# A change to a kernel

A Trainium2 kernel in raw Bass. Each change is traced through the code before it is run; then its result is given, and at the end why.

## The inputs

From the reference program:

~~~python
D_MODEL = 1024
BATCH = 1
SEQ = 256
DEPTH = 2
N_A = DEPTH // 2
N_B = DEPTH - N_A
CHUNK = 64
LEFT_CHUNKS = 8
BAND = (LEFT_CHUNKS + 1) * CHUNK
PAD = LEFT_CHUNKS * CHUNK
D_RNN = D_MODEL
LRU_BLOCKS = 8
LRU_BW = D_RNN // LRU_BLOCKS
CONV_W = 4
LRU_C = 8.0
N_HEADS = 16
HEAD_DIM = D_MODEL // N_HEADS
MAX_REL = 2 * CHUNK
MIN_REL = -(CHUNK - 1)
NREL = MAX_REL - MIN_REL + 1
D_FF = 4 * D_MODEL
EPS = 1e-6
DEPTH_2 = 1
MOBA_HEADS = 8
MOBA_HEAD_DIM = 64
MOBA_BLOCK = 256
MOBA_TOPK = 3
MOBA_QCHUNK = 64
SWA_Q_HEADS = 8
SWA_KV_HEADS = 2
SWA_HEAD_DIM = 64
SWA_WINDOW = 128
SWA_BLOCK = 128
MEM_HEADS = 4
MEM_HEAD_DIM = 128
MEM_LEN = 256
NUM_BUCKETS = 32
MAX_EXACT = NUM_BUCKETS // 2
REL_MAX_DISTANCE = 128
N_SELF_HEADS = MOBA_HEADS + SWA_Q_HEADS
FFN_HIDDEN = 2816
CONV_WIDTH = 3
RMS_EPS = 1e-6
MOBA_W = MOBA_HEADS * MOBA_HEAD_DIM
SWA_QW = SWA_Q_HEADS * SWA_HEAD_DIM
SWA_KVW = SWA_KV_HEADS * SWA_HEAD_DIM
MEM_W = MEM_HEADS * MEM_HEAD_DIM
_drawn_inputs = setup_inputs
def setup_inputs(seed=0):
    out = dict(first_inputs(seed))
    for name, value in second_inputs(seed + 1).items():
        if name != "x":
            out[name + "_2"] = value
    return out
def setup_inputs(seed=0):
    import zlib
    import numpy as np
    out = dict(_drawn_inputs(seed))
    spreads = {}
    factors = {'a_b_gate': 8.0,
     'kv_norm': 3.765,
     'k_norm': 8.0,
     'b_norm': 8.0,
     'b_q_norm': 8.0,
     'b_rel_bias': 6.947,
     'norm_ffn_post_2': 7.733,
     'norm_mem_2': 8.0,
     'swa_sinks_2': 33.808,
     'ffn_conv_b_2': 4.705,
     'norm_mix_post_2': 4.293,
     'rel_bias_2': 8.0,
     'w_branch_moba_2': 3.237,
     'w_branch_swa_2': 3.695}
    for name, (base, spread) in spreads.items():
        noise = np.random.default_rng([zlib.crc32(name.encode()), seed]).standard_normal(out[name].shape)
        drawn = base * np.exp(spread * noise) if base else spread * noise
        out[name] = __import__('jax').numpy.asarray(drawn.astype(out[name].dtype))
    for name, factor in factors.items():
        out[name] = (out[name] * factor).astype(out[name].dtype)
    return out
~~~

## The kernel

This version passes the check below. Parts that the changes do not touch are left out, as marked.

~~~python
from contextlib import ExitStack
import numpy as np
import concourse.bass as bass
from concourse import mybir
F32 = mybir.dt.float32
F32R = mybir.dt.float32r
ALU = mybir.AluOpType
ACT = mybir.ActivationFunctionType
AX_X = mybir.AxisListType.X
P = 128
T = 256
TT = T // P
# ... lines 13 to 21 left out
SLOTS = 4
LEAD = 3
# ... lines 24 to 30 left out
U_G2 = [108, 112, 118]
# ... lines 32 to 41 left out
G_QMB, G_KMB, G_QSW, G_KSW, G_QME = 84, 88, 92, 96, 97
# ... lines 43 to 45 left out
def steps_of_units():
    n = []
    for u in range(N_UNITS):
# ... lines 49 to 55 left out
        elif U_QKV <= u < U_G2[0]:
            n.append([2, 2, 2, 2, 1, 1, 2, 2, 2, 2, 2][u - U_QKV])
        elif U_G2[0] <= u < U_OUT2:
# ... lines 59 to 71 left out
B_MEMV, B_VMB, B_VSW = range(3)
# ... lines 73 to 79 left out
DEFERRED = (2, 3, 4, 5)
XN_OF = [2 * (n - sum(d < n for d in DEFERRED)) for n in range(7)]
XT_OF = [n + (n > 0) + sum(d < n for d in DEFERRED) for n in range(7)]
DS_MLP0, DS_KQV, DS_MLP1, DS_FFN, DS_MIX = 0, 2, 4, 6, 8
def bank_of(g):
# ... lines 85 to 91 stand in the diff
        if b <= g < b + 8:
            return (1, 0, 2, 3)[(g - b) % 4]
    return g % 2 if G_G2[0] <= g < G_FFN else g % 4
def ring_of(g):
    if g in (G_BR[0], G_BR[0] + 1, G_BR[1], G_BR[1] + 1):
        return 2
    if g == G_QME + 2:
# ... lines 99 to 102 left out
def bass_blocks(nc, A, out):
# ... lines 104 to 153 left out
    with ctx:
# ... lines 155 to 192 left out
        probT2 = sb("probT2", [P, 2, 3 * P])
        PS = ctx.enter_context(nc.psum_tensor("PS", [P, 8, 512], F32))
        def area(o, n):
            return arena[:, o:o + n]
        S = [2048 * i for i in range(5)]
        XRO = 5 * 2048
        AO = XRO + 2072
        xn = area(S[0], 2048).rearrange("p (t n) -> p t n", t=TT)
        xrec = area(XRO, 8 * 259).rearrange("p (k n) -> p k n", k=8)
        xc = area(S[1], 2048).rearrange("p (k n) -> p k n", k=8)
        gate = area(S[2], 2048).rearrange("p (k n) -> p k n", k=8)
        rg = area(S[3], 2048).rearrange("p (k n) -> p k n", k=8)
        ig = area(S[4], 2048).rearrange("p (k n) -> p k n", k=8)
        av = area(AO, 2048).rearrange("p (k n) -> p k n", k=8)
        sq = area(XRO, 2048).rearrange("p (k n) -> p k n", k=8)
        up = area(S[1], 1024).rearrange("p (b m n) -> p b m n", b=2, m=2)
        kT = area(S[1], 2048).rearrange("p (k n) -> p k n", k=8)
        qT = area(S[2], 2048).rearrange("p (k n) -> p k n", k=8)
        vtok = area(S[3], 2048).rearrange("p (t n) -> p t n", t=TT)
        kqh = [area(S[4] + 1024 * i, 1024).rearrange("p (t n) -> p t n", t=TT) for i in range(2)]
        bias1 = area(XRO, 4096).rearrange("p (h n) -> p h n", h=16)
        prob4 = area(S[0], 1536).rearrange("p (b n) -> p b n", b=4)
        prob_me = area(S[0], 1024).rearrange("p (b n) -> p b n", b=2)
        probT_me = area(S[0] + 1024, 1024).rearrange("p (b n) -> p b n", b=2)
        qT_mb = area(S[1], 1024).rearrange("p (k n) -> p k n", k=4)
        kT_mb = area(S[1] + 1024, 1024).rearrange("p (k n) -> p k n", k=4)
        qT_sw = area(S[2], 1024).rearrange("p (k n) -> p k n", k=4)
# ... lines 220 to 226 stand in the diff
        fu = area(S[1], 4 * 258).rearrange("p (k n) -> p k n", k=4)
        fc = area(S[2], 4 * 256).rearrange("p (k n) -> p k n", k=4)
        gpost = area(S[3], 2048).rearrange("p (t n) -> p t n", t=2)
        junk = area(S[4], 2048).rearrange("p (t n) -> p t n", t=TT)
        rows_in = area(S[1], 512).rearrange("p (k n) -> p k n", k=4)
        erow = area(S[2], 768).rearrange("p (k n) -> p k n", k=2)
        onehot = area(S[3], 384)
        relb = area(S[3] + 512, 16)
# ... lines 235 to 238 left out
        s_evac = sem("group_evac")
        s_bev = sem("token_evac")
# ... lines 241 to 276 left out
        s_S, s_Sfree, s_max, s_exp, s_p, s_pt, s_ptc, s_pv = (
            sem("scores"), sem("scores_read"), sem("row_max"), sem("exps"), sem("probs"),
            sem("probs_transposed"), sem("probsT"), sem("pv"))
        s_ohi, s_olo = sem("attn_hi"), sem("attn_lo")
# ... lines 281 to 299 left out
        def out_of(H):
            return H // 2 if H < 32 else 16 + (H - 32)
# ... lines 302 to 308 left out
        ubr = area(S[2], 1024).rearrange("p (b n) -> p b n", b=4)
        def xnT(bank, k):
            b = bank + 2 * (k // 4)
            return PS[:, b:b + 2, P * (k % 4):P * (k % 4) + P]
        def resT(k):
            b, c = 2 * (k // 4) + k % 2, T * (k // 2 % 2)
# ... lines 315 to 330 stand in the diff
        KV_BANKS = {U_K: (4, 6), U_V: (5, 7), U_K1: (5, 7), U_V1: (4, 6)}
        Q_BANKS = ((4, 0), (6, 1))
        KQT_BANKS = {KQ_K0: (2, 3), KQ_Q0: (2, 3), KQ_Q1: (5, 7), KQ_K1: (5, 7)}
        def pieces(bank0=4):
# ... lines 335 to 389 left out
        def _(pool):
# ... lines 391 to 455 left out
            pool.wait_ge(s_Sfree, 16)
# ... lines 457 to 465 left out
            for b in (1, 2):
                if b == 2:
                    pool.wait_ge(s_pv, 36)
                    for i, name in enumerate(("norm_mix_post_2", "norm_ffn_post_2")):
                        pool.dma_start(gpost[:, i, :], A[name][0].partition_broadcast(P)).then_inc(s_gp, 16)
                for k in range(8):
                    g = G_BR[b] + k
                    pool.wait_ge(s_evac, g + 1)
# ... lines 474 to 482 left out
        def _(act):
# ... lines 484 to 488 left out
            def split(u, it=0, units=0, steps=0, part=None):
                if u is None or u >= N_UNITS:
                    return
                s = u % SLOTS
                act.wait_ge(s_landed[s], it * (16 * units // SLOTS) + LANDED(u))
                if u >= SLOTS:
                    act.wait_ge(s_step, it * steps + AFTER[u - SLOTS])
                if u in U_SWQ:
                    act.activation(swq(whi, s, 0)[0], swq(raw, s, 0)[1], ACT.Copy)
                    act.activation(swq(whi, s, 1)[0], swq(raw, s, 1)[1], ACT.Copy).then_inc(s_hi, 1)
                    return
                if part is not None:
                    c = UNIT // 2 * part
                    ins = act.activation(whi[:, s, c:c + UNIT // 2], raw[:, s, c:c + UNIT // 2], ACT.Copy)
                    if part == 1:
                        ins.then_inc(s_hi, 1)
                    elif u in HALVED:
                        ins.then_inc(s_whh, 1)
                    return
                act.activation(whi[:, s, :], raw[:, s, :], ACT.Copy).then_inc(s_hi, 1)
            def evac(g, step, dst, func=ACT.Copy, scale=1.0):
                act.wait_ge(s_step, step)
                act.activation(dst, PS[:, bank_of(g), 0:T], func, scale=scale).then_inc(s_evac, 1)
            def unit_a(u, g, dsts, func=ACT.Copy, scale=1.0):
# ... lines 513 to 530 left out
            def lift_hi(n, outs, u_last):
                i = 0
                for o, (X, row) in enumerate(outs):
                    if o == 1:
                        act.wait_ge(s_step, AFTER[u_last])
                    for k in range(KT):
# ... lines 537 to 540 left out
                        act.activation(X[:, k, 0, :], resT(k), ACT.Copy,
# ... lines 542 to 548 left out
            def norm_hi(n, outs, bank=0):
                act.wait_ge(s_xnT, XT_OF[n] + 1)
                i = 0
                for X, row in outs:
                    for k in KO:
                        if i >= 2:
                            act.wait_ge(s_xlo, NORM_HI[n] + i - 1)
                        act.activation(X[:, k, 0, :].rearrange("p (t n) -> p t n", t=TT), xnT(bank, k), ACT.Copy,
# ... lines 557 to 564 left out
            def first_half(w, h, done):
                at = slice(UNIT // 2 * h, UNIT // 2 * h + UNIT // 2)
                act.activation(whi[:, w, at], raw[:, w, at], ACT.Copy).then_inc(done, 1)
# ... lines 568 to 574 left out
            act.activation(vecs[:, R_ANORM:R_ANORM + 8], PS[:, 6, 448:456], ACT.Copy).then_inc(s_gain, 1)
            act.wait_ge(s_gain, 1)
            for k in range(KT):
# ... lines 578 to 581 left out
                act.activation(XA[:, k, 0, :], resT(k), ACT.Copy, scale=vecs[:, R_ANORM + k:R_ANORM + k + 1])\
# ... lines 583 to 592 left out
            act.activation(vecs[:, 8:P], PS[:, 6, 8:P], ACT.Copy).then_inc(s_vecs, 1)
# ... lines 594 to 597 left out
            def rec_unit(i):
                u, g = U_REC[i], G_REC[i]
                split(u + LEAD)
                for m, k in enumerate((2 * i, 2 * i + 1)):
                    act.wait_ge(s_step, BEFORE(u) + m + 1)
                    v = PS[:, bank_of(g + m), 0:T]
                    act.activation(xrec[:, k, 3:3 + T], v, ACT.Copy)
                    act.activation(xc[:, k, :], v, ACT.Identity, scale=vecs[:, R_CW + 24 + k:R_CW + 25 + k],
                                   bias=vecs[:, R_CB + k:R_CB + k + 1]).then_inc(s_evac, 1)
            def conv_hi(i):
                for k in (2 * i, 2 * i + 1):
                    act.wait_ge(s_convd, k + 1)
                    act.activation(XB[:, k, 0, :], xc[:, k, :], ACT.Copy).then_inc(s_ch, 1)
# ... lines 611 to 657 left out
            for h in range(2):
                v = gate[:, 4 * h:4 * h + 4, :]
                act.wait_ge(s_evac, G_GATE[2 * h + 1] + 2)
# ... lines 661 to 665 left out
            for k in range(2):
                act.wait_ge(s_y, k + 1)
                act.activation(XA[:, 4 * k:4 * k + 4, 0, :], xc[:, 4 * k:4 * k + 4, :], ACT.Copy).then_inc(s_yh, 1)
# ... lines 669 to 671 left out
            def mlp(layer):
                u0, g0, p0 = mlp_base(layer)
                st0 = BEFORE(u0)
                def hid(j, it=0):
                    act.wait_ge(s_relu, it * 2 + p0 + j + 1)
                    act.activation(XB[:, 2 * (j % 2):2 * (j % 2) + 2, 0, :], up[:, j % 2], ACT.Copy).then_inc(s_hh, 1)
                def low_part(g, dst, step, it=0):
                    act.wait_ge(s_step, it * 6 + step)
                    act.activation(dst, PS[:, bank_of(g), T:2 * T], ACT.Copy).then_inc(s_low, 1)
# ... lines 681 to 708 left out
            def kq_evac(r):
# ... lines 710 to 712 left out
                for j, b in enumerate(KQT_BANKS[r]):
                    act.activation(dst[:, k0 + 2 * j:k0 + 2 * j + 2, :], PS[:, b, :].rearrange("p (k n) -> p k n", k=2),
                                   ACT.Copy, scale=headg[:, isq:isq + 1]).then_inc(s_kqev, 1)
            def values_out(u, c):
                act.wait_ge(s_step, AFTER[u + 1])
                act.activation(vtok[:, 0, 512 * c:512 * c + 512], PS[:, KV_BANKS[u][0], :], ACT.Copy,
# ... lines 719 to 732 left out
            def exps(H):
                pr, _, r = place_of(H)
                act.wait_ge(*((s_Sfree, H + 1) if H < 24 else (s_max, H - 23)))
                if H < 32:
                    act.activation(pr[:, 0:P], pr[:, 0:P], ACT.Exp, scale=-1.0, bias=snmax[:, r, 0:1],
                                   accum_out=ssum[:, r, 0:1])
                    ins = act.activation(pr[:, P:3 * P], pr[:, P:3 * P], ACT.Exp, scale=-1.0, bias=snmax[:, r, 1:2],
                                         accum_out=ssum[:, r, 1:2])
                else:
                    act.wait_ge(s_pt, max(H - 1, 32))
                    for t in range(TT):
                        ins = act.activation(pr[:, T * t:T * t + T], PS[:, score_bank(H), T * t:T * t + T], ACT.Exp,
                                             bias=snmax[:, r, t:t + 1], accum_out=ssum[:, r, t:t + 1])
                if 24 <= H < 32:
                    ins = act.activation(ssink[:, r, :], snmax[:, r, :], ACT.Exp, bias=sinks[:, head_of(H) - 8:head_of(H) - 7])
                ins.then_inc(s_exp, 1)
            def probs_out(H):
# ... lines 750 to 767 stand in the diff
                A, B = 2 * p, 2 * p + 1
                if p == 0:
                    probs_out(A)
                if p < 7:
                    exps(A + 2)
                    if p == 0:
                        probs_out(B)
                    elif p < 4:
                        probs_out(A)
                    exps(B + 2)
# ... lines 778 to 780 left out
                if p:
                    attn_hi(A - 1)
                if p >= 4:
                    probs_out(A)
# ... lines 785 to 792 left out
                if p:
                    probs_out(B)
# ... lines 795 to 805 left out
            attn_hi(15)
# ... lines 807 to 814 left out
            act.activation(rstd_row[:], PS[:, 7, 0:T], ACT.Copy).then_inc(s_row, 1)
            for i in range(2, 11):
                unit_b(U_QKV + i)
            def gates(b, k, H, last):
                if k % 2 == 0:
                    split(U_G2[b] + k // 2 + LEAD)
                if H < last:
                    exps(H + 1)
                if H <= last:
                    probs_out(H)
                act.wait_ge(s_evac, G_G2[b] + k + 1)
                act.activation(g_br[b][:, k, :], g_br[b][:, k, :], ACT.Tanh, scale=0.5).then_inc(s_tanh, 1)
                if H - 1 <= last and k:
                    attn_hi(H - 1)
            def gate_tanh(k):
# ... lines 830 to 850 stand in the diff
            for k in range(8):
                gates(2, k, 32 + k, 35)
            for b in (1, 2):
                for i in range(2):
                    split(U_BR[b] + i + LEAD)
            for k in range(2):
                act.wait_ge(s_sum, 8 + 4 * (k + 1))
                act.activation(XA[:, 4 * k:4 * k + 4, 0, :], merged[:, 4 * k:4 * k + 4, :], ACT.Copy, scale=0.5)\
# ... lines 859 to 881 left out
            act.activation(rstd_row[:], PS[:, 6, 0:T], ACT.Copy).then_inc(s_row, 1)
            def ffn_tap2(g0, e, j):
                for m in range(2):
                    f, c = 2 * e + m, e * 22 + 2 * j + m
                    act.wait_ge(s_evac, g0 + m + 1)
                    act.activation(fc[:, f, :], fu[:, f, 2:2 + T], ACT.Identity, scale=fvec[:, 1, c:c + 1],
                                   bias=fvec[:, 1, 44 + c:45 + c]).then_inc(s_fc, 1)
            for j in range(FFN_STEPS):
# ... lines 890 to 901 left out
                act.activation(XB[:, 2 * (j % 2):2 * (j % 2) + 2, 0, :], fc[:, 0:2, :], ACT.Copy).then_inc(s_fh, 1)
# ... lines 903 to 905 left out
        def _(pe):
            def group(g, slot, m, view, ktiles, X, it=0, groups=0, k0=0, xready=None):
                if g >= ring_of(g):
                    pe.wait_ge(s_evac, it * groups + g - ring_of(g) + 1)
                hi, lo = view(whi, slot), view(wlo, slot)
                for i, k in enumerate(KO if ktiles == KT else range(ktiles)):
                    if xready is not None:
                        pe.wait_ge(s_xlo, xready + i + 1)
                    for w, part in ((hi, 0), (hi, 1), (lo, 0)):
                        ins = pe.matmul(PS[:, bank_of(g), 0:T], w[:, k, P * m:P * m + P], X[:, k0 + k, part, :],
                                        start=(i == 0 and part == 0 and w is hi), stop=(i == ktiles - 1 and w is lo),
                                        skip_group_check=True)
                ins.then_inc(s_step, 1)
            def both_parts(bank, hi, lo, x, opens, closes):
                pe.matmul(PS[:, bank, :].rearrange("p (e n) -> p e n", e=2), hi, x, start=opens, stop=False,
                          skip_group_check=True)
                return pe.matmul(PS[:, bank, 0:T], lo, x[:, 0, :], start=False, stop=closes, skip_group_check=True)
            def group_both(g, slot, m, it, groups):
                pe.wait_ge(s_evac, it * groups + g - ring_of(g) + 1)
                hi, lo = W8(whi, slot), W8(wlo, slot)
                for i, k in enumerate(KO):
                    ins = both_parts(bank_of(g), hi[:, k, P * m:P * m + P], lo[:, k, P * m:P * m + P], XA[:, k],
# ... lines 928 to 931 left out
            def unit_a(u, g, X=XA, xready=None):
                have(u)
                for m in range(2):
                    group(g + m, u % SLOTS, m, W8, KT, X, xready=xready if m == 0 else None)
# ... lines 936 to 941 left out
            def first_up(u, g, n, second_half, both=False):
                have(u)
                for m in range(2):
                    pe.wait_ge(s_evac, g + m - ring_of(g + m) + 1)
                hi, lo = W8(whi, u % SLOTS), W8(wlo, u % SLOTS)
                for k in range(KT):
# ... lines 948 to 950 left out
                    for m in range(2):
                        at = slice(P * m, P * m + P)
                        if both:
                            ins = both_parts(bank_of(g + m), hi[:, k, at], lo[:, k, at], XA[:, k], k == 0, k == KT - 1)
                        else:
                            for w, part in ((hi, 0), (hi, 1), (lo, 0)):
                                ins = pe.matmul(PS[:, bank_of(g + m), 0:T], w[:, k, at], XA[:, k, part, :],
                                                start=(k == 0 and part == 0 and w is hi), stop=(k == KT - 1 and w is lo),
# ... lines 959 to 961 left out
            def tokens(slot, view, ktiles, X, k0, bank, n, first, last, c0=0, width=512, pieces_=False, lift=None,
                       k_from=0):
                hi, lo = view(whi, slot), view(wlo, slot)
                def add(t, c, k, part, w, opens, closes):
                    return pe.matmul(PS[:, bank + n * t + c, 0:width], X[:, k0 + k, part, P * t:P * t + P],
                                     w[:, k, c0 + 512 * c:c0 + 512 * c + width], start=opens, stop=closes,
                                     skip_group_check=True)
                if last and pieces_:
                    for t, c, _ in (pieces() if lift is None else pieces_c()):
                        if lift is not None and (t, c) == (TT - 1, n - 1):
                            res_T(0, lift, 2)
                        for k in range(k_from, ktiles):
                            for part, w in ((0, hi), (0, lo), (1, hi)):
# ... lines 975 to 979 left out
                for k in range(ktiles):
                    for t in range(TT):
                        for part, w in ((0, hi), (0, lo), (1, hi)):
# ... lines 983 to 986 left out
            def layer_b(u, X, bank=4, pieces_=True, ready=None, lift=None):
                for i in range(4):
# ... lines 989 to 991 left out
                    tokens((u + i) % SLOTS, W2, 2, X, 2 * i, bank, 2, i == 0, i == 3, pieces_=pieces_,
# ... lines 993 to 1016 left out
            for u in range(2):
                g = G_REC[u]
                hi, lo = W8(whi, u % SLOTS), W8(wlo, u % SLOTS)
                for k in range(KT):
# ... lines 1021 to 1024 left out
                    for m in range(2):
                        for w, part in ((hi, 0), (hi, 1), (lo, 0)):
                            ins = pe.matmul(PS[:, bank_of(g + m), 0:T], w[:, k, P * m:P * m + P], XA[:, k, part, :],
                                            start=(k == 0 and part == 0 and w is hi), stop=(k == KT - 1 and w is lo),
# ... lines 1029 to 1061 left out
            for i in range(2):
                unit_a(U_MEMK + i, G_MEMK + 2 * i, X=XB, xready=NORM_HI[1] if i == 0 else None)
            for i in range(2):
                have(U_MEMV + i)
                if i == 0:
                    pe.wait_ge(s_evac, G_MEMK + 2)
# ... lines 1068 to 1097 left out
            def half_columns(u, i, X, k):
                t_banks = KV_BANKS[u]
                hi, lo = W4(whi, (u + i) % SLOTS), W4(wlo, (u + i) % SLOTS)
                for t in range(TT):
                    for part_, w in ((0, hi), (0, lo), (1, hi)):
                        ins = pe.matmul(PS[:, t_banks[t], :], X[:, 4 * i + k, part_, P * t:P * t + P], w[:, k, :],
# ... lines 1104 to 1132 left out
            for i in range(4):
                have(U_Q + i)
                hi, lo = W2(whi, (U_Q + i) % SLOTS), W2(wlo, (U_Q + i) % SLOTS)
                for k in range(2):
                    for t in range(TT):
                        for part_, w in ((0, hi), (0, lo), (1, hi)):
# ... lines 1139 to 1150 left out
                    if (i, k) == (1, 3):
                        kq_T(KQ_Q0)
                    ins = half_columns(U_K1, i, XA, k)
                ins.then_inc(s_step, 1)
# ... lines 1155 to 1161 stand in the diff
                        q = (qT if H < 16 else qT_mb if H < 24 else qT_sw)[at:at + 64, n, :]
                        k = kT_sw[at:at + 64, :] if H >= 24 else (kT if H < 16 else kT_mb)[at:at + 64, n, :]
                        if not last:
                            pe.matmul(PS[:, bank, 0:P], q[:, 0:P], k[:, 0:P], start=True, stop=False,
                                      skip_group_check=True)
                        else:
                            pe.matmul(PS[:, bank, P:3 * P], q[:, P:T], k[:, :], start=False, stop=True,
                                      skip_group_check=True).then_inc(s_S, 1)
            def pv_pair(p):
# ... lines 1171 to 1187 stand in the diff
                if H in (32, 33):
                    pe.wait_ge(s_evac, G_BR[0] + H - 25)
                else:
                    pe.wait_ge(s_exp, H - 1)
                for t in range(TT):
                    ins = pe.matmul(PS[:, bank, T * t:T * t + T], qT_me[:, H - 32, P * t:P * t + P],
                                    kT_me[:, H - 32, :], start=(t == 0), stop=(t == 1), skip_group_check=True)
                ins.then_inc(s_S, 1)
            CAUSAL = [0, P, 2 * P]
            FULL = [0, 2 * P, P, 3 * P]
# ... lines 1198 to 1204 stand in the diff
                ins.then_inc(s_pt, 1)
            def pv(H):
                o = out_of(H)
                pe.wait_ge(s_ptc, H + 1)
                pe.wait_ge(s_olo, o - 1)
                pT = place_of(H)[1]
                for j in range(2):
                    ins = pe.matmul(PS[:, out_bank(H), 0:T], v_me[:, j, P * (H - 32):P * (H - 32) + P],
                                    pT[:, T * j:T * j + T], start=(j == 0), stop=(j == 1), skip_group_check=True)
                ins.then_inc(s_pv, 1)
            def part(u, i, k, t, X, opens=False):
                hi, lo = W2(whi, u % SLOTS), W2(wlo, u % SLOTS)
                for part_, w in ((0, hi), (0, lo), (1, hi)):
                    for c in range(2):
                        ins = pe.matmul(PS[:, 4 + 2 * t + c, :], X[:, 2 * i + k, part_, P * t:P * t + P],
# ... lines 1220 to 1222 left out
            def fill(j):
# ... lines 1224 to 1235 left out
                if t == 0:
                    have(U_O + i)
                    pe.wait_ge(s_olo, 2 * i + k + 1)
# ... lines 1239 to 1247 left out
            score_pair(0)
            next_fill(2)
            for p in range(8):
                if p == 3:
                    pe.wait_ge(s_kqev, 8)
                if p < 7:
                    score_pair(p + 1)
# ... lines 1255 to 1258 left out
                if p:
                    pv_pair(p - 1)
                for e in range(2):
# ... lines 1262 to 1264 left out
                    probs_T(2 * p + e)
# ... lines 1266 to 1268 left out
            pv_pair(7)
            next_fill()
            pe.wait_ge(s_olo, 8)
# ... lines 1272 to 1293 left out
            hi, lo = W8(whi, u % SLOTS), W8(wlo, u % SLOTS)
            for t in range(TT):
                for k in range(KT):
                    for part, w in ((0, hi), (0, lo), (1, hi)):
                        ins = pe.matmul(PS[:, 5, P * t:P * t + P], XA[:, k, part, P * t:P * t + P], w[:, k, P:T],
# ... lines 1299 to 1308 stand in the diff
                    score(H + 1)
                u = U_G2[b] + k // 2
                have(u)
                group(G_G2[b] + k, u % SLOTS, k % 2, W8, KT, XA)
                if H <= last:
                    probs_T(H)
                if H - 1 <= last and k:
                    pv(H - 1)
            def branch(b, k):
                u = U_BR[b] + k // 4
                have(u)
                if k == 2 and b < 2:
                    pe.wait_ge(*((s_Sfree, 32) if b == 0 else (s_exp, 36)))
                group(G_BR[b] + k, u % SLOTS, k % 4, W4, 4, XB, k0=4 * (b % 2))
            def gate_group(k):
# ... lines 1324 to 1344 stand in the diff
            for k in range(8):
                gates(2, k, 32 + k, 35)
            pe.wait_ge(s_olo, 20)
            for b in (1, 2):
                for k in range(8):
# ... lines 1350 to 1354 left out
            def out2_piece(i, t, c):
                s = (U_OUT2 + i) % SLOTS
                hi, lo = W2(whi, s), W2(wlo, s)
                for k in range(2):
                    for part_, w in ((0, hi), (0, lo), (1, hi)):
# ... lines 1360 to 1417 left out
        def _(dve):
# ... lines 1419 to 1423 left out
            def split(u, it=0, units=0, part=None):
                if u is None or u >= N_UNITS:
                    return
                s = u % SLOTS
                if part == 0:
                    dve.wait_ge(s_whh, HALVED.index(u) + 1)
                else:
                    dve.wait_ge(s_hi, it * units + u + 1)
                if part is not None:
                    c = slice(UNIT // 2 * part, UNIT // 2 * part + UNIT // 2)
                    ins = dve.tensor_tensor(wlo[:, s, c], raw[:, s, c], whi[:, s, c].bitcast(F32), ALU.subtract)
                    if part == 1:
                        ins.then_inc(s_lo, 1)
                    return
                if u in U_SWQ:
                    for j in range(2):
                        ins = dve.tensor_tensor(swq(wlo, s, j)[0], swq(raw, s, j)[1], swq(whi, s, j)[0].bitcast(F32),
                                                ALU.subtract)
                    ins.then_inc(s_lo, 1)
                    return
                dve.tensor_tensor(wlo[:, s, :], raw[:, s, :], whi[:, s, :].bitcast(F32), ALU.subtract).then_inc(s_lo, 1)
# ... lines 1445 to 1450 left out
            def add_lift(product, u_last, n, outs, late, scale=None):
# ... lines 1452 to 1465 left out
                for o, (X, row) in enumerate(outs):
                    if o == 1:
                        split(late)
                    for k in range(KT):
# ... lines 1470 to 1473 left out
                        dve.scalar_tensor_tensor(X[:, k, 1, :], resT(k), vecs[:, row + k:row + k + 1],
                                                 X[:, k, 0, :].bitcast(F32), ALU.mult, ALU.subtract).then_inc(s_xlo, 1)
                if len(outs) == 1:
                    split(late)
            def norm_lo(n, outs, bank=0, late=None):
                i = NORM_HI[n]
                for o, (X, row) in enumerate(outs):
                    if o == 1:
                        split(late)
                    for k in KO:
                        i += 1
                        dve.wait_ge(s_xhi, i)
                        hi, lo = (X[:, k, j, :].rearrange("p (t n) -> p t n", t=TT) for j in range(2))
                        dve.scalar_tensor_tensor(lo, xnT(bank, k), vecs[:, row + k:row + k + 1], hi.bitcast(F32),
                                                 ALU.mult, ALU.subtract).then_inc(s_xlo, 1)
# ... lines 1489 to 1513 left out
            def first_lo(u, h, ready, done):
                dve.wait_ge(ready, u + 1)
                at = slice(UNIT // 2 * h, UNIT // 2 * h + UNIT // 2)
                dve.tensor_tensor(wlo[:, u, at], raw[:, u, at], whi[:, u, at].bitcast(F32), ALU.subtract).then_inc(done, 1)
            for h, (ready, done) in enumerate(((s_hi0, s_lo0), (s_hi, s_lo))):
# ... lines 1519 to 1521 left out
                for k in range(4 * h, 4 * h + 4):
                    dve.wait_ge(s_xhi, NORM_HI[0] + k + 1)
                    dve.scalar_tensor_tensor(XA[:, k, 1, :], resT(k), vecs[:, R_ANORM + k:R_ANORM + k + 1],
                                             XA[:, k, 0, :].bitcast(F32), ALU.mult, ALU.subtract).then_inc(s_xlo, 1)
# ... lines 1526 to 1547 left out
            def conv(i):
                dve.wait_ge(s_evac, G_REC[i] + 2)
# ... lines 1550 to 1558 left out
            def conv_lo(i):
                for k in (2 * i, 2 * i + 1):
                    dve.wait_ge(s_ch, k + 1)
                    dve.tensor_tensor(XB[:, k, 1, :], xc[:, k, :], XB[:, k, 0, :].bitcast(F32), ALU.subtract)\
# ... lines 1563 to 1579 left out
            def y_lo(k):
                dve.wait_ge(s_yh, k + 1)
                dve.tensor_tensor(XA[:, 4 * k:4 * k + 4, 1, :], xc[:, 4 * k:4 * k + 4, :],
                                  XA[:, 4 * k:4 * k + 4, 0, :].bitcast(F32), ALU.subtract).then_inc(s_yl, 1)
# ... lines 1584 to 1609 left out
            dve.tensor_copy(v_me[:], PS[:, 0:2, :]).then_inc(s_bev, 1)
# ... lines 1611 to 1614 left out
            def mlp(layer):
                u0, g0, p0 = mlp_base(layer)
                def sum_parts(g, dst, it=0):
                    dve.wait_ge(s_low, it * 4 + 2 * p0 + g - g0 + 1)
                    dve.tensor_tensor(dst, PS[:, bank_of(g), 0:T], dst, ALU.add).then_inc(s_evac, 1)
                def relu2(j, g, it=0):
                    dve.wait_ge(s_evac, it * 4 + g + 2)
                    dve.scalar_tensor_tensor(up[:, j % 2], up[:, j % 2], 0.0, up[:, j % 2], ALU.max, ALU.mult)\
                       .then_inc(s_relu, 1)
                def hid_lo(j, it=0):
                    dve.wait_ge(s_hh, it * 2 + p0 + j + 1)
                    k = 2 * (j % 2)
                    dve.tensor_tensor(XB[:, k:k + 2, 1, :], up[:, j % 2], XB[:, k:k + 2, 0, :].bitcast(F32),
                                      ALU.subtract).then_inc(s_hl, 1)
# ... lines 1629 to 1686 left out
            def row_max(H):
                pr, _, r = place_of(H)
                bank = score_bank(H)
                dve.wait_ge(s_S, H + 1)
                if H < 32:
                    if H >= 4:
                        dve.wait_ge(s_pt, H - 3)
                    h = head_of(H)
                    own, both = bias1[:, h, P - 1::-1], bias1[:, h, ::-1]
                    sinking = H >= 24
                    least = smax if sinking else snmax
                    dve.tensor_tensor_reduce(pr[:, 0:P], PS[:, bank, 0:P], own, -1.0, 3.0e38, ALU.add,
                                             ALU.min, least[:, r, 0:1])
                    ins = dve.tensor_tensor_reduce(pr[:, P:3 * P], PS[:, bank, P:3 * P], both, -1.0, 3.0e38,
                                                   ALU.add, ALU.min, least[:, r, 1:2])
                    ins.then_inc(s_Sfree, 1)
                    if sinking:
                        dve.wait_ge(s_Sfree, H + 1)
                        dve.tensor_scalar(snmax[:, r, :], smax[:, r, :], nsinks[:, head_of(H) - 8:head_of(H) - 7], None,
                                          ALU.min).then_inc(s_max, 1)
                else:
                    link(dve.tensor_reduce(smax[:, r, :], PS[:, bank, :].rearrange("p (t n) -> p t n", t=TT), AX_X,
                                           ALU.max))
                    dve.tensor_scalar(snmax[:, r, :], smax[:, r, :], -1.0, None, ALU.mult).then_inc(s_max, 1)
            def norm_probs(H):
                pr, _, r = place_of(H)
                dve.wait_ge(s_exp, H + 1)
                if 24 <= H < 32:
                    link(dve.tensor_tensor(ssum[:, r, :], ssum[:, r, :], ssink[:, r, :], ALU.add))
                link(dve.reciprocal(srec[:, r, :], ssum[:, r, :]))
                w = P if H < 32 else T
                dve.tensor_scalar(pr[:, 0:w], pr[:, 0:w], srec[:, r, 0:1], None, ALU.mult)
                dve.tensor_scalar(pr[:, w:w + T], pr[:, w:w + T], srec[:, r, 1:2], None, ALU.mult).then_inc(s_p, 1)
            def attn_lo(H):
                if not ends_out(H):
                    return
# ... lines 1723 to 1729 stand in the diff
            row_max(0)
            row_max(1)
            norm_probs(0)
            norm_probs(1)
            for p in range(8):
                A, B = 2 * p, 2 * p + 1
                if p < 7:
                    row_max(A + 2)
                    row_max(B + 2)
# ... lines 1739 to 1744 left out
                    norm_probs(A + 2)
                    norm_probs(B + 2)
# ... lines 1747 to 1751 left out
                if p:
                    attn_lo(A - 1)
# ... lines 1754 to 1764 left out
            attn_lo(15)
# ... lines 1766 to 1768 left out
            def rows_out(u, g, dsts, scale=1.0):
                for m, dst in enumerate(dsts):
                    dve.wait_ge(s_step, BEFORE(u) + m + 1)
                    dve.scalar_tensor_tensor(dst, PS[:, bank_of(g + m), 0:T], scale, rstd_row[:], ALU.mult, ALU.mult)\
                       .then_inc(s_evac, 1)
# ... lines 1774 to 1787 left out
            ins.then_inc(s_bev, 1)
# ... lines 1789 to 1792 left out
            for t in range(TT):
                ins = dve.tensor_scalar(v_sw[:, t, :], PS[:, 5, P * t:P * t + P], dsc[:, DS_MIX + t:DS_MIX + t + 1], None,
                                        ALU.mult)
            ins.then_inc(s_bev, 1)
            def gates(b, k, H, last):
                if H <= last:
                    norm_probs(H)
                if H < last:
                    row_max(H + 1)
                if k % 2 == 0:
                    split(U_G2[b] + k // 2 + LEAD)
                dve.wait_ge(s_step, BEFORE(U_G2[b]) + k + 1)
                dve.tensor_tensor(g_br[b][:, k, :], PS[:, bank_of(G_G2[b] + k), 0:T], rstd_row[:], ALU.mult)\
                   .then_inc(s_evac, 1)
                if H - 1 <= last and k:
                    attn_lo(H - 1)
            def branch(b, k):
# ... lines 1810 to 1815 left out
                dve.scalar_tensor_tensor(dst, g_br[b][:, k, :], 1.0, PS[:, bank_of(g), 0:T], ALU.add, ALU.mult)\
                   .then_inc(s_evac, 1)
            def gate_out2(k):
                b = k // 8
                dve.wait_ge(s_step, BEFORE(U_G2[b]) + k % 8 + 1)
                dve.tensor_tensor(g_br[b][:, k % 8, :], PS[:, bank_of(G_G2[b] + k % 8), 0:T], rstd_row[:], ALU.mult)\
                   .then_inc(s_evac, 1)
            def mem_q_out(i, m):
                dve.wait_ge(s_step, BEFORE(U_QKV + 9 + i) + m + 1)
                dve.scalar_tensor_tensor(qT_me[:, 2 * i + m, :], PS[:, bank_of(G_QME + 2 * i + m), 0:T], float(P) ** -0.5,
                                         rstd_row[:], ALU.mult, ALU.mult).then_inc(s_evac, 1)
# ... lines 1827 to 1853 stand in the diff
                if k % 4 == 1:
                    split(U_BR[0] + k // 4 + LEAD)
            row_max(32)
            for k in range(8):
                gates(2, k, 32 + k, 35)
            def merged_lo(k):
                dve.wait_ge(s_mh, k + 1)
                dve.scalar_tensor_tensor(XA[:, 4 * k:4 * k + 4, 1, :], merged[:, 4 * k:4 * k + 4, :], 0.5,
                                         XA[:, 4 * k:4 * k + 4, 0, :].bitcast(F32), ALU.mult, ALU.subtract)\
# ... lines 1863 to 1898 left out
            for k in range(KT):
                dve.wait_ge(s_xhi, NORM_HI[6] + k + 1)
                dve.scalar_tensor_tensor(XA[:, k, 1, :], resT(k), vecs[:, R_FFN + k:R_FFN + k + 1],
                                         XA[:, k, 0, :].bitcast(F32), ALU.mult, ALU.subtract).then_inc(s_xlo, 1)
# ... lines 1903 to 1916 left out
            for j in range(FFN_STEPS):
                u = U_FFN if j == 0 else U_FFN + 2 + 3 * (j - 1)
                for e in range(2):
                    if j == 0 and e == 0:
                        dve.wait_ge(s_row, 2)
                    for m in range(2):
                        g = G_FFN + 4 * j + 2 * e + m
                        dve.wait_ge(s_step, BEFORE(u + e) + m + 1)
                        dve.tensor_tensor(fu[:, 2 * e + m, 2:2 + T], PS[:, bank_of(g), 0:T], rstd_row[:], ALU.mult)\
                           .then_inc(s_evac, 1)
# ... lines 1927 to 1933 left out
                dve.tensor_tensor(XB[:, k:k + 2, 1, :], fc[:, 0:2, :], XB[:, k:k + 2, 0, :].bitcast(F32),
                                  ALU.subtract).then_inc(s_fl, 1)
# ... lines 1936 to 1949 left out
def kernel(**inputs):
# ... lines 1951 to 1955 left out
    arrays, A = {}, {}
    for name in _INS + ['bucket_onehot']:
# ... lines 1958 to 1960 left out
        A[name] = nc.dram_tensor(f"in_{name}", a.shape, _mybir.dt.from_np(a.dtype), kind="ExternalInput").ap()
# ... lines 1962 to 1965 left out
~~~

## The check

Each version is built for the chip and then run in the instruction-level simulator with its race detector on. The run must end, and the outputs must be finite and agree with the reference within bounds. A version can fail by a data race, a semaphore race, a deadlock, NaN or inf, wrong values, a read of memory that it has not written, or a refusal by the build. The simulator fills memory that was never written with NaN and refuses most reads of bytes that still belong to an earlier tile.

## Change 1, to the kernel above

~~~diff
--- before.py
+++ after.py
@@ -85,7 +85,7 @@
     if g in (G_MLP0, G_MLP0 + 1, G_MLP1, G_MLP1 + 1, G_QMB, G_QMB + 1):
         return 4 + 2 * (g % 2)
     if G_QME <= g < G_QME + 4:
-        return (1, 4, 0, 5)[g - G_QME]
+        return (1, 6, 0, 7)[g - G_QME]
     if g in [f + i for f in (G_REC[0], G_FFN) for i in range(2)]:
         return 4 + g % 2
     for b in G_BR:
@@ -220,7 +220,8 @@
         qT_me = area(S[2] + 1024, 1024).rearrange("p (k n) -> p k n", k=4)
         v_mb = area(S[3], 1024).rearrange("p (t n) -> p t n", t=TT)
         kT_sw = area(S[3] + 1024, T)
-        v_sw = area(S[3] + 1536, 256).rearrange("p (t n) -> p t n", t=TT)
+        probT4 = [probT2[:, 0, :], probT2[:, 1, :], area(S[0] + 1536, 384), area(S[3] + 1536, 384)]
+        v_sw = area(S[3] + 1280, 256).rearrange("p (t n) -> p t n", t=TT)
         gA, gB = (area(o, 2048).rearrange("p (k n) -> p k n", k=8) for o in (S[4], XRO))
         g_br = [gA, gB, gA]
         merged = kT
@@ -315,16 +316,22 @@
             return PS[:, b, c:c + T]
         def place_of(H):
             if H < 32:
-                return prob4[:, H % 4, :], probT2[:, H % 2, :], H % 4
+                return prob4[:, H % 4, :], probT4[H % (2 if H < 16 else 4)], H % 4
             return prob_me[:, H % 2, :], probT_me[:, H % 2, :], H % 3
         def head_of(H):
             return H % 16 if H < 24 else 8 + (H - 24) // 2 + 4 * (H % 2)
+        def in_quad(H):
+            return 16 <= H < 32
         def score_bank(H):
-            return 2 + H % 2
+            return 2 + H % (4 if in_quad(H) else 2)
         def pt_bank(H):
-            return 0 if H < 16 else 4 + H % 2
+            return 0 if H < 16 else 6 if in_quad(H) else 4 + H % 2
         def out_bank(H):
-            return 1 if H < 16 else 6 + out_of(H) % 2
+            return 1 if H < 16 else 7 if in_quad(H) else 6 + out_of(H) % 2
+        def out_col(H):
+            return T * (H // 2 % 2) if in_quad(H) else 0
+        def pv_done(H):
+            return H // 4 * 4 + 4 if in_quad(H) else H + 1
         FILLS = [[0, 1], [1, 1], [1, 1], [0, 1], [2, 1], [2, 1], [2, 1], [1, 1]]
         SPLIT_AT = {4: U_V1, 5: U_V1 + 1, 6: U_O}
         HALVED = [u + LEAD for u in (U_K1 + 1, U_V1, U_V1 + 1, U_O, U_O + 1, U_O + 2)]
@@ -750,18 +757,18 @@
                 n = 384 if H < 32 else 512
                 act.wait_ge(s_pt, H + 1)
                 if H >= 2:
-                    act.wait_ge(s_pv, H - 1 if H < 32 else max(H - 1, 32))
+                    act.wait_ge(s_pv, H - 1 if H < 16 else H - 3 if H < 32 else max(H - 1, 32))
                 act.activation(place_of(H)[1][:, 0:n], PS[:, pt_bank(H), 0:n], ACT.Copy).then_inc(s_ptc, 1)
             def attn_hi(H):
                 if not ends_out(H):
                     return
                 o = out_of(H)
-                act.wait_ge(s_pv, H + 1)
+                act.wait_ge(s_pv, pv_done(H))
                 X, k = attn_dst(o)
                 if o >= 8:
                     if (o - 8) % 4 == 0 and o >= 16:
                         act.wait_ge(s_step, AFTER[U_BR[0] + 1])
-                act.activation(X[:, k, 0, :], PS[:, out_bank(H), 0:T], ACT.Copy).then_inc(s_ohi, 1)
+                act.activation(X[:, k, 0, :], PS[:, out_bank(H), out_col(H):out_col(H) + T], ACT.Copy).then_inc(s_ohi, 1)
             exps(0)
             exps(1)
             for p in range(8):
@@ -830,21 +837,23 @@
                 b = k // 8
                 act.wait_ge(s_evac, G_G2[b] + k % 8 + 1)
                 act.activation(g_br[b][:, k % 8, :], g_br[b][:, k % 8, :], ACT.Tanh, scale=0.5).then_inc(s_tanh, 1)
-            exps(16)
-            exps(17)
-            for i in range(8):
-                A, B = 16 + 2 * i, 17 + 2 * i
-                if i < 7:
-                    exps(A + 2)
-                    exps(B + 2)
-                if i:
-                    attn_hi(A - 1)
-                split(U_G2[i // 4] + i % 4 + LEAD)
-                gate_tanh(2 * i)
-                probs_out(A)
-                probs_out(B)
-                gate_tanh(2 * i + 1)
+            for e in range(4):
+                exps(16 + e)
+            for q in range(4):
+                H0 = 16 + 4 * q
+                if q:
+                    attn_hi(H0 - 3)
+                    attn_hi(H0 - 1)
+                for e in range(4):
+                    if e % 2 == 0:
+                        i = 2 * q + e // 2
+                        split(U_G2[i // 4] + i % 4 + LEAD)
+                    gate_tanh(4 * q + e)
+                    probs_out(H0 + e)
+                    if q < 3:
+                        exps(H0 + 4 + e)
             split(U_BR[0] + LEAD)
+            attn_hi(29)
             attn_hi(31)
             split(U_BR[0] + 1 + LEAD)
             exps(32)
@@ -1155,7 +1164,7 @@
             def score_pair(p):
                 A, B = 2 * p, 2 * p + 1
                 if p:
-                    pe.wait_ge(s_Sfree, A)
+                    pe.wait_ge(s_Sfree, A if A < 16 else A // 4 * 4)
                 for last in range(2):
                     for H in (A, B):
                         at, bank, n = 64 * (H % 2), score_bank(H), H // 2 if H < 16 else H // 2 % 4
@@ -1171,17 +1180,18 @@
                 A, B = 2 * p, 2 * p + 1
                 pe.wait_ge(s_ptc, B + 1)
                 if p:
-                    pe.wait_ge(s_olo, p if p < 8 else p - 1)
+                    pe.wait_ge(s_olo, p if p < 8 else p // 2 * 2)
                 for last in range(2):
                     for H in (A, B):
                         lo, pT = 64 * (H % 2), place_of(H)[1]
                         c = 64 * H if H < 16 else 64 * (H - 16) if H < 24 else lo
                         v = (vtok if H < 16 else v_mb if H < 24 else v_sw)[:, last, c:c + 64]
+                        oc = out_col(H)
                         if not last:
-                            pe.matmul(PS[lo:lo + 64, out_bank(H), 0:T], v, pT[:, 0:T], start=True, stop=False,
+                            pe.matmul(PS[lo:lo + 64, out_bank(H), oc:oc + T], v, pT[:, 0:T], start=True, stop=False,
                                       skip_group_check=True)
                         else:
-                            pe.matmul(PS[lo:lo + 64, out_bank(H), P:T], v, pT[:, T:T + P], start=False, stop=True,
+                            pe.matmul(PS[lo:lo + 64, out_bank(H), oc + P:oc + T], v, pT[:, T:T + P], start=False, stop=True,
                                       skip_group_check=True).then_inc(s_pv, 1)
             def score(H):
                 bank = score_bank(H)
@@ -1198,7 +1208,7 @@
             def probs_T(H):
                 pe.wait_ge(s_p, H + 1)
                 if H >= 1:
-                    pe.wait_ge(s_ptc, H if H < 16 else H - 1)
+                    pe.wait_ge(s_ptc, H if H < 32 else H - 1)
                 at = CAUSAL if H < 32 else FULL
                 for i, c in enumerate(at):
                     ins = pe.transpose(PS[:, pt_bank(H), P * i:P * i + P], place_of(H)[0][:, c:c + P], ident[:])
@@ -1299,10 +1309,12 @@
                                         start=(t == 0 and k == 0 and part == 0 and w is hi),
                                         stop=(t == 1 and k == KT - 1 and part == 1), skip_group_check=True)
             ins.then_inc(s_step, 1)
+            pe.wait_ge(s_bev, B_VMB + 1)
             unit_a(U_QKV + 9, G_QME)
             pe.wait_ge(s_evac, G_KSW)
-            score_pair(8)
             pe.wait_ge(s_bev, B_VSW + 1)
+            for p in (8, 9):
+                score_pair(p)
             unit_a(U_QKV + 10, G_QME + 2)
             def gates(b, k, H, last):
                 if H < last:
@@ -1324,21 +1336,22 @@
                 u = U_G2[k // 8] + k % 8 // 2
                 have(u)
                 group(G_G2[k // 8] + k % 8, u % SLOTS, k % 2, W8, KT, XA)
-            for i in range(8):
-                A, B = 16 + 2 * i, 17 + 2 * i
-                if i < 7:
-                    score_pair(9 + i)
-                if i:
-                    pv_pair(7 + i)
-                gate_group(2 * i)
-                if i == 0:
-                    pe.wait_ge(s_evac, G_QME + 4)
-                probs_T(A)
-                probs_T(B)
-                gate_group(2 * i + 1)
+            for q in range(4):
+                if q < 3:
+                    for p in (10 + 2 * q, 11 + 2 * q):
+                        score_pair(p)
+                if q:
+                    for p in (6 + 2 * q, 7 + 2 * q):
+                        pv_pair(p)
+                for e in range(4):
+                    gate_group(4 * q + e)
+                    if (q, e) == (0, 0):
+                        pe.wait_ge(s_evac, G_QME + 4)
+                    probs_T(16 + 4 * q + e)
             pe.wait_ge(s_olo, 12)
             branch(0, 0)
-            pv_pair(15)
+            for p in (14, 15):
+                pv_pair(p)
             for k in range(1, 8):
                 branch(0, k)
             score(32)
@@ -1723,7 +1736,8 @@
                 o = out_of(H)
                 dve.wait_ge(s_ohi, o + 1)
                 X, k = attn_dst(o)
-                dve.tensor_tensor(X[:, k, 1, :], PS[:, out_bank(H), 0:T], X[:, k, 0, :].bitcast(F32), ALU.subtract)\
+                dve.tensor_tensor(X[:, k, 1, :], PS[:, out_bank(H), out_col(H):out_col(H) + T], X[:, k, 0, :].bitcast(F32),
+                                  ALU.subtract)\
                    .then_inc(s_olo, 1)
             kq_scale(KQ_Q1)
             dve.wait_ge(s_b1, 1)
@@ -1827,27 +1841,32 @@
             mem_q_out(0, 0)
             mem_q_out(0, 1)
             dve.wait_ge(s_b2, 2)
-            row_max(16)
-            row_max(17)
+            for e in range(4):
+                row_max(16 + e)
             split(U_QKV + 9 + LEAD)
             mem_q_out(1, 0)
             norm_probs(16)
             norm_probs(17)
             mem_q_out(1, 1)
+            norm_probs(18)
             split(U_QKV + 10 + LEAD)
-            for i in range(8):
-                A, B = 16 + 2 * i, 17 + 2 * i
-                if i < 7:
-                    row_max(A + 2)
-                    row_max(B + 2)
-                    norm_probs(A + 2)
-                    norm_probs(B + 2)
-                if i:
-                    attn_lo(A - 1)
-                gate_out2(2 * i)
-                split(U_G2[i // 4] + i % 4 + LEAD)
-                gate_out2(2 * i + 1)
+            for q in range(4):
+                H0 = 16 + 4 * q
+                norm_probs(H0 + 3)
+                if q:
+                    attn_lo(H0 - 3)
+                    attn_lo(H0 - 1)
+                for e in range(4):
+                    gate_out2(4 * q + e)
+                    if e % 2 == 0:
+                        i = 2 * q + e // 2
+                        split(U_G2[i // 4] + i % 4 + LEAD)
+                    if q < 3:
+                        if e:
+                            norm_probs(H0 + 3 + e)
+                        row_max(H0 + 4 + e)
             branch(0, 0)
+            attn_lo(29)
             attn_lo(31)
             for k in range(1, 8):
                 branch(0, k)
~~~

### Trace

1. The diff, hunk by hunk.
 - `bank_of`: memory-query groups G_QME..+3 (97..100) go to PSUM banks 1, 6, 0, 7.
 - Arena: `probT4` adds two buffers, S[0]+1536 and S[3]+1536, 384 columns each. `v_sw` moves to S[3]+1280.
 - Helpers: for heads 16..31, scores use banks 2..5, transposes bank 6, and outputs bank 7 in two column halves (`out_col`). `pv_done` is added.
 - ACT: new `s_pv` counts in `probs_out` and `attn_hi`; the loop runs over quads of four heads.
 - PE: new counts in `score_pair`, `pv_pair` and `probs_T`; a new `s_bev` wait; a quad loop.
 - DVE: `attn_lo` reads `out_col`; a quad loop.

2. Arena space. `prob4` covers S[0] 0..1536, so `probT4[2]` is at 1536..1920, inside the 2048. In S[3], `v_mb` is 0..1024, `kT_sw` 1024..1280, `v_sw` 1280..1536 and `probT4[3]` 1536..1920: all disjoint.
 Later users: `probT_me` slot 1 covers S[0] 1536..2048 and is written by `probs_out(33)` after `s_pv` 32. `gpost` over S[3] waits for `s_pv` 36. Both follow the last read by pv of head 31. Each new buffer is written by `probs_out` before PE's `s_ptc` wait lets it be read.

3. Reuse of `probT4`. Does `s_pv >= H - 3` suffice at H=16? It gives 13, yet slot 0 was last used by head 14. ACT has already run `attn_hi(15)`, which waits `pv_done(15)` = 16, so heads 14 and 15 are finished. For H=20 the wait is 17, so head 16, the slot's last user, is done. This closes.

4. Score banks. `score_pair(8)` and `(9)` wait `s_Sfree` 16. Banks 2 and 3 last held groups 94 and 95, covered by `s_evac` 96. Bank 5 held the v_sw product, covered by `s_bev` B_VSW+1. The last printed use of bank 4 is group 84, covered by the same evac count. Pairs 10 and 11 wait `20//4*4` = 20, so `row_max` 16..19 has read banks 2..5. Pairs 14 and 15 wait 28.
 After the quads, `branch(0, 2)` waits `s_Sfree` 32 before writing bank 2, which also frees bank 4 for `probs_T(32)`.

5. Transpose bank 6. Group 98 lies there. PE waits `s_evac` G_QME+4 before `probs_T(16)`. Each later `probs_T(H)` waits `s_ptc >= H`, so the previous head has been copied out. `pv(32)` writes bank 6 after `s_ptc` 33. Closed.
 The left-out lines hide which banks the v_mb product takes; the new wait on B_VMB+1 precedes group 98 whichever they are.

6. Deadlock check.
 - First quad: PE issues pairs 10 and 11, then gate group 0, then `probs_T(16)`. DVE does `norm_probs(19)`, `gate_out2(0)`, the split, then `row_max(20)`, which waits `s_pt` 17, met by `probs_T(16)`. ACT does the split, `gate_tanh(0)`, `probs_out(16)`, then `exps(20)`, which waits `s_Sfree` 21. DVE's `norm_probs(20)` at e=1 follows that.
 - q=1: pair 12 waits `s_Sfree` 24. `row_max(23)` needs `s_pt` 20, which needs `norm_probs(19)`, already issued. `pv_pair(8)` and `(9)` wait `s_ptc` 18 and 20 and `s_olo` 8.
 - q=3: pairs 12 and 13 wait `s_olo` 12. Afterwards pair 14 waits 14, met by `attn_lo(25)` and `(27)`.
 No cycle is found.

7. Bias and gate overlap. `gB` shares XRO with bias heads 0..7. `gate_out2(8)` first writes it at q=2; `row_max(16..23)` ran on DVE in earlier trips, and on PE pair 12's wait for `s_Sfree` 24 comes before gate group 8, whose `s_step` count `gate_out2(8)` waits for. Closed.

8. Bank 7, PE side. A quad's first pair writes columns 0:256 and the second 256:512. The second pair's `start=True` clears written-bits of the whole bank over its quadrants. The Trainium skill's PSUM page says only bits, not data, are cleared, and the first pair's groups are already closed. A and B lie on partitions 0..63 and 64..127, in different quadrants. Values stay right.
 The next quad overwrites only after `s_olo`: p=10 waits 10, meaning heads 17 and 19 were both read. `attn_hi` waits `pv_done(17)` = 20, so ACT does not read while PE writes the other half.

9. Bank 7, the two readers. At q=1, ACT issues `attn_hi(17)` and directly after it `attn_hi(19)`:
 `act.activation(X[:, k, 0, :], PS[:, out_bank(H), out_col(H):out_col(H) + T], ACT.Copy).then_inc(s_ohi, 1)`.
 The first reads bank 7 columns 0:256 and raises `s_ohi` to 9. DVE's `attn_lo(17)` waits `dve.wait_ge(s_ohi, o + 1)` with o=8, so 9 releases it, and it reads bank 7 columns 0:256 on all partitions. Is `attn_hi(19)` held until that read ends? Its waits are `s_pv` 20, already met, and for o=9 the `s_step` wait is not taken (`o >= 16` is false). Nothing on ACT waits for `s_olo`. So ACT's read of columns 256:512 and DVE's read of columns 0:256 are unordered, in the same bank and the same four quadrants.

10. Does read against read count? The PSUM page of the Trainium skill states that two engines on one bank and quadrant at once collide, ScalarE-read with VectorE-read included, at disjoint columns too, and that readers mostly get wrong data. The old layout put successive outputs in banks 6 and 7 alternately through `6 + out_of(H) % 2`, so ACT's next copy was in another bank from DVE's subtraction. `norm_hi` likewise waits `s_xlo`, `NORM_HI[n] + i - 1`, although its destinations are distinct; together with the banks `xnT` selects, that looks like spacing of the two readers.
 Here both of a quad's outputs share bank 7 and no such spacing exists.

11. Repeats. The same pair appears at q=2 (`attn_hi(21)`, `attn_hi(23)` against `attn_lo(21)`) and at q=3 (heads 25 and 27). At the end, `attn_hi(29)` and `attn_hi(31)` are again back to back on ACT against `attn_lo(29)`. Heads 32 and up return to alternating banks; `pv(33)` on bank 7 waits `s_olo` 16, so it is clean.

12. Weighing. The arena, counts, bank hand-overs to PE and progress all close. The remaining fault is the unordered ACT and DVE access to bank 7, first met at heads 17 and 19. It exists in the ordering on every schedule, and `s_ohi` 9 releases DVE just as ACT goes on to its second copy, so overlap is also likely in time. The forecast is a PSUM bank conflict reported as a data race; the residual doubt is whether two reads at disjoint columns are flagged.

Verdict before the run: it fails with a data race (chance of passing: 21 in 100).

### Result

The version failed with a data race.

~~~text
PsumBankConflict: PSUM bank conflict (core 0): DVE READ(PS) and the earlier Activation READ(PS) both use PSUM bank 7, partitions 0-31, and nothing orders them: the earlier instruction is Activation instruction #481 and engine DVE is only synchronized with Activation instructions through #480.
Prior Instruction I-1392 : ACT Activation wait:S[pv]>=20 out=[dt.float32r@XB_set+512:[[4096, 128], [1, 256]]] in=[dt.float32@PS_set+3840:[[4096, 128], [1, 256]], 0, 1, 0] func=ActivationFunctionType.Copy  update:S[attn_hi]++1
Current Instruction I-8368 : DVE TensorTensor wait:S[attn_hi]>=9 out=[dt.float32r@XB_set+256:[[4096, 128], [1, 256]]] in=[dt.float32@PS_set+3584:[[4096, 128], [1, 256]], dt.float32@XB_set:[[4096, 128], [1, 256]]] op=AluOpType.subtract  update:S[attn_lo]++1
~~~

## Trying a fix

Step 9 found this fault. Activation #481 is `attn_hi(19)`, reading 3840 (bank 7, column 256); DVE at 3584 is `attn_lo(17)`, released by `attn_hi` 9. Waiting for 10, both copies of the quad, orders these readers and also mends heads 21/23, 25/27 and 29/31.

~~~diff
--- before.py
+++ after.py
@@ -1735,5 +1735,5 @@
                     return
                 o = out_of(H)
-                dve.wait_ge(s_ohi, o + 1)
+                dve.wait_ge(s_ohi, o // 2 * 2 + 2 if in_quad(H) else o + 1)
                 X, k = attn_dst(o)
                 dve.tensor_tensor(X[:, k, 1, :], PS[:, out_bank(H), out_col(H):out_col(H) + T], X[:, k, 0, :].bitcast(F32),
~~~

DVE now touches bank 7 only after both ACT copies of a quad. The next quad's ACT copies follow PE's outputs, which wait for `s_olo` 10, 12 or 14. Both copies are adjacent on ACT and need no DVE result between them, so no cycle appears, and the last quad waits for 16. Heads 32 and up keep `o + 1` and alternate banks. The remaining risk is a later conflict that this stop hid, perhaps resting on left-out lines. Chance of passing: 85 in 100.

The patched version passed the check.

The pass confirms that waiting for both copies of a quad cures the fault, and no second fault showed. It does not show the chip's behaviour, since the patched version was not run on one. What is given up is the overlap of DVE's first subtraction with ACT's second copy in each quad. A wait on `s_olo` before the second copy in `attn_hi` is another place to mend, untried here.

## Why change 1 failed

The rule that decides the case is the PSUM page's in the Trainium skill, and the check enforces it: two engines may not use one bank and quadrant at once, reads against reads included. Before the change, `6 + out_of(H) % 2` put the next ACT copy in the other bank, and `pv_pair`'s wait on `s_olo` p - 1 kept that bank's next output behind DVE's read. A chip would be harmed where the reads overlap: `PSUM_COLLISION` and mostly wrong data (not run).

The trace in hindsight. The forecast before the run was right. Step 9 decided it, and step 10 supplied the rule. Step 7 has one slip: `row_max(16..23)` did not all run "in earlier trips" of the quad loop. Heads 16 to 19 run before it and 20 to 23 at q=0; its conclusion stands. Step 10's reading of `norm_hi` as spacing of two readers is a guess. Step 5 leaves the v_mb banks to left-out lines, and step 9's "Nothing on ACT waits for `s_olo`" is shown only for the printed ACT lines, which include all of `attn_hi`'s body. The first result settles step 12's doubt: reads at disjoint columns are flagged. The patched version's pass agrees with step 12 that the rest closes.

To carry over. When a change packs outputs that lay in alternating PSUM banks into column halves of one bank, check that accesses by any two engines (TensorE, ScalarE, VectorE) to the same 32-partition quadrant of that bank are ordered with each other, reads against reads included.
